# A change to a kernel

A Trainium2 kernel in raw Bass. Each change is traced through the code before it is run; then its result is given, and at the end why.

## The inputs

From the reference program:

~~~python
D_MODEL = 1024
BATCH = 1
SEQ = 512
DEPTH = 2
N_HEADS = 16
HEAD_DIM = D_MODEL // N_HEADS
D_FF = -(-8 * D_MODEL // (3 * 256)) * 256
N_A_LAYERS = DEPTH // 2
N_B_LAYERS = DEPTH - N_A_LAYERS
BLOCK = 128
ROPE_THETA = 10000.0
NORM_EPS = 1e-6
DILATED_BRANCHES = ((128, 1), (512, 4), (2048, 16))
DEPTH_2 = 1
CHUNK = 64
D_SHORT = D_MODEL
D_CONF = D_MODEL
SHORT_K = 3
CONF_K = 31
D_FF_2 = -(-8 * D_MODEL // (3 * 256)) * 256
N_MOD = 6
EPS = 1e-6
LN_EPS = 1e-5
SPLITS = (D_SHORT, 2 * D_SHORT, 3 * D_SHORT,
          3 * D_SHORT + D_CONF, 3 * D_SHORT + 2 * D_CONF,
          3 * D_SHORT + 2 * D_CONF + D_MODEL)
D_IN = 3 * D_SHORT + 2 * D_CONF + 2 * D_MODEL
_drawn_inputs = setup_inputs
def setup_inputs(seed=0):
    out = dict(first_inputs(seed))
    for name, value in second_inputs(seed + 1).items():
        if name != "x":
            out[name + "_2"] = value
    return out
def setup_inputs(seed=0):
    import zlib
    import numpy as np
    out = dict(_drawn_inputs(seed))
    spreads = {}
    factors = {'norm_mix': 3.285,
     'norm_kv': 8.0,
     'norm_ffn': 2.92,
     'norm_final': 2.728,
     'norm_mix_g_2': 3.016,
     'conv_conf_b_2': 27.103,
     'conf_ln_g_2': 51.937,
     'conf_ln_b_2': 183.037,
     'norm_ffn_g_2': 3.701}
    for name, (base, spread) in spreads.items():
        noise = np.random.default_rng([zlib.crc32(name.encode()), seed]).standard_normal(out[name].shape)
        drawn = base * np.exp(spread * noise) if base else spread * noise
        out[name] = __import__('jax').numpy.asarray(drawn.astype(out[name].dtype))
    for name, factor in factors.items():
        out[name] = (out[name] * factor).astype(out[name].dtype)
    return out
~~~

## The kernel

This version passes the check below. Parts that the changes do not touch are left out, as marked.

~~~python
from contextlib import ExitStack
import numpy as np
import concourse.bass as bass
from concourse import mybir
F32 = mybir.dt.float32
F32R = mybir.dt.float32r
BF16 = mybir.dt.bfloat16
ALU = mybir.AluOpType
ACT = mybir.ActivationFunctionType
P = 128
SEQ = 512
D = 1024
KD = D // P
HEADS = 16
HD = 64
# ... lines 16 to 18 left out
PARTS = (8, 8, 6)
# ... lines 20 to 23 left out
BLK = 128
NB = SEQ // BLK
NEG = -1e30
U_QKV = (0, 50)
U_WO = (12, 62)
U_FFN = (16, 66, 140)
U_CONF, U_SHORT, U_GA, U_GB, U_CO, U_OUT = 100, 108, 120, 128, 132, 136
# ... lines 31 to 40 stand in the diff
    0, 8, 16, 24, 32, 40, 48, 56, 64, 72, 80, 88, 96, 104)
V_SW = V_ADA + 48
V_CW = V_SW + KD * SHORT_K
V_ALL = V_CW + KD * CONF_K
# ... lines 45 to 56 left out
    half = HD // 2
# ... lines 58 to 80 left out
def wait_apart(eng, sem, value, passed):
    eng.wait_ge(sem, value)
    if not isinstance(value, int):
        eng.sem_inc(passed, 1)
def loop(eng, lo, hi, body, peel=False):
# ... lines 86 to 90 left out
def build_program(nc, x_t, const_d, vec_d, stream, ada_w, out_t):
    with ExitStack() as ctx:
        def sb(name, shape, dt=F32, stack=ctx):
            return stack.enter_context(nc.sbuf_tensor(name, shape, dt))
        def sem(name):
            return ctx.enter_context(nc.semaphore(name))
        h = sb("h", [P, KD, SEQ])
        xh, xl = sb("xh", [P, KD, SEQ], F32R), sb("xl", [P, KD, SEQ], F32R)
# ... lines 99 to 102 left out
        con = sb("con", [P, C_ALL])
        vec = sb("vec", [P, V_ALL])
        ntri, nones = sb("ntri", [P, P], F32R), sb("nones", [P, P], F32R)
        idb, maskb = sb("idb", [P, P], BF16), sb("maskb", [P, P], BF16)
        rstd = sb("rstd", [P, SEQ])
        ssum = sb("ssum", [P, SEQ])
        sq = [sb(f"sq{s}", [P, SEQ]) for s in range(2)]
# ... lines 110 to 133 stand in the diff
            aprod = sb("aprod", [P, KD, P], F32, r)
            asum = [sb(f"asum{s}", [P, P], F32, r) for s in range(2)]
        PADC = CONF_K - 1
        PADS = SHORT_K - 1
        cin = sb("cin", [P, KD, PADC + SEQ])
        acc = sb("acc", [P, KD, SEQ])
# ... lines 140 to 149 stand in the diff
        w_hi, w_lo = sem("w_hi"), sem("w_lo")
        used = sem("used")
        evac = [sem("evac0"), sem("evac1")]
        consts = sem("consts")
        cs_ready = sem("cs_ready")
        ss_clear = sem("ss_clear")
        sq_ready, sq_added = sem("sq_ready"), sem("sq_added")
# ... lines 157 to 163 left out
        x_hi, x_lo = sem("x_hi"), sem("x_lo")
        x2_hi, x2_lo = sem("x2_hi"), sem("x2_lo")
        z_done, z_abs, z_exp, z_ln = sem("z_done"), sem("z_abs"), sem("z_exp"), sem("z_ln")
        sp_ready, sp_hi, sp_lo, cum = sem("sp_ready"), sem("sp_hi"), sem("sp_lo"), sem("cum")
        w_exp = sem("w_exp")
        pv_done = sem("pv_done")
        qk_hi, qk_lo = sem("qk_hi"), sem("qk_lo")
        v_tr, v_nat = sem("v_tr"), sem("v_nat")
        perm, rot = sem("perm"), sem("rot")
# ... lines 173 to 179 stand in the diff
        ada_fold, ada_sum, ada_mm = sem("ada_fold"), sem("ada_sum"), sem("ada_mm")
        modc_ready, gmc_ready, y_ready = sem("modc_ready"), sem("gmc_ready"), sem("y_ready")
        padded = sem("padded")
# ... lines 183 to 189 left out
        passed = sem("passed")
        block = ctx.enter_context(nc.Block())
        def f32(ap):
            return ap.bitcast(F32)
# ... lines 194 to 197 left out
        ident = con[:, C_ID:C_ID + P]
        ones = con[:, C_ONE:C_ONE + P]
        ssum2 = con[:, C_COUNT:C_COUNT + SEQ]
        Q_IN, Q_FFN0, Q_MID, Q_FFN1, Q_FIN, Q_VAR, Q_FFN2, Q_OUT = range(8)
        S_IN, S_FFN0, S_MID, S_FFN1, S_FIN, S_MIX2, S_MEAN, S_VAR, S_FFN2, S_OUT = range(10)
# ... lines 203 to 249 left out
        def _(eng):
# ... lines 251 to 261 left out
            def residual(u0, rnd, gains=None, gains2=None, gains_sq=None, last=False):
                def pair(u):
                    for s in range(2):
# ... lines 265 to 274 left out
                        if gains_sq is not None:
                            wait_apart(eng, sq2_added, n + 1, passed)
                            eng.activation(tmp[s][:, :], tile(h, n), ACT.Square,
                                           scale=col(vec, gains_sq + n)).then_inc(sq2_ready, 1)
# ... lines 279 to 282 left out
            def attention(layer):
                base = PAIRS * layer
                def slot(i, par, gemm=True, attn=True):
                    p = 2 * i + par
                    a, gp = p - 1, p + base
                    def step(j):
                        g = 3 * par + j
                        return U_QKV[layer] + 3 * i + g // 2, g % 2
                    def split(j):
# ... lines 292 to 376 stand in the diff
                    slot(i + 1, 0)
                slot(PAIRS // 2 - 1, 1)
                slot(PAIRS // 2, 0, gemm=False)
            def ffn(which, hid, last):
                u, f = U_FFN[which], FT * which
                for part, nt in enumerate(PARTS):
# ... lines 383 to 439 left out
                    def step(j):
                        g = 3 * par + j
                        return U_SHORT + 3 * i + g // 2, g % 2
# ... lines 443 to 495 left out
        def _(eng):
            def split_lo(u, s):
                if isinstance(u, int) and u >= U_END:
                    return
                eng.wait_ge(w_hi, 2 * u + s + 1)
                eng.tensor_tensor(wl[s][:, :, :], raw[s][:, :, :], f32(wh[s][:, :, :]), ALU.subtract).then_inc(w_lo, 1)
# ... lines 502 to 525 left out
            def statistic(idx, eps, between=None):
                r = idx - (idx > S_MEAN)
                eng.wait_ge(stat, idx + 1)
                eng.tensor_scalar(var4[:, :], O[:, 0:NB], 1.0 / D, eps, ALU.mult, ALU.add).then_inc(var_ready, 1)
                eng.wait_ge(root_ready, r + 1)
                eng.tensor_tensor(tmp[0][:, :].rearrange("p (b t) -> p b t", b=NB),
                                  ident.unsqueeze(1).to_broadcast([P, NB, P]),
                                  root4[:, :].unsqueeze(2).to_broadcast([P, NB, P]), ALU.mult).then_inc(diag_ready, 1)
                if between is not None:
                    split_lo(*between)
                eng.wait_ge(spread, r + 1)
                eng.tensor_copy(rstd[:, :], O[:, :]).then_inc(rstd_ready, 1)
            def attention(layer):
                base = PAIRS * layer
                def slot(i, par, gemm=True, attn=True):
                    p = 2 * i + par
                    a, gp = p - 1, p + base
# ... lines 543 to 549 stand in the diff
                            wait(eng, qk_lo, 2 * gp)
                        else:
                            wait(eng, v_tr, gp)
                        if j == 0:
                            eng.scalar_tensor_tensor(qkv[j][:, :], G[s][:, :], HD ** -0.5, rstd[:, :], ALU.mult,
# ... lines 555 to 639 stand in the diff
                    slot(i + 1, 0)
                slot(PAIRS // 2 - 1, 1)
                slot(PAIRS // 2, 0, gemm=False)
            def ffn(which, last):
                u, f = U_FFN[which], FT * which
                for part, nt in enumerate(PARTS):
                    def hidden(v):
                        n = v - u
                        if which < 2:
                            eng.wait_ge(used, 2 * v + 1)
                            wait(eng, silu, n + f)
                            eng.tensor_tensor(gs[:, :], G[0][:, :], rstd[:, :], ALU.mult).then_inc(evac[0], 1)
# ... lines 652 to 696 left out
            def conv_end(t):
# ... lines 698 to 701 left out
                eng.scalar_tensor_tensor(tile(acc, t), tile(acc, t), col(vec, V_CB + t), tmp[0][:, :], ALU.add,
                                         ALU.add).then_inc(u_ready, 1)
# ... lines 704 to 707 left out
            eng.wait_ge(in_con, 16)
            for dst, c in ((ntri, C_NTRI), (nones, C_NONE), (idb, C_ID), (maskb, C_MASK)):
                eng.tensor_copy(dst[:, :], con[:, c:c + P]).then_inc(consts, 1)
            statistic(S_IN, EPS)
            eng.wait_ge(rstd_ready, 1)
            attention(0)
            residual(U_WO[0], x_before=KD, gains=V_FFN0)
# ... lines 715 to 720 stand in the diff
            residual(U_WO[1], x_before=3 * KD, gains=V_FFN1)
# ... lines 722 to 730 stand in the diff
            def diagonal():
                eng.tensor_tensor(tmp[0][:, :].rearrange("p (b t) -> p b t", b=NB),
                                  ident.unsqueeze(1).to_broadcast([P, NB, P]),
                                  root4[:, :].unsqueeze(2).to_broadcast([P, NB, P]), ALU.mult).then_inc(diag_ready, 1)
            def output(n):
                eng.scalar_tensor_tensor(h[:, n, :], h[:, n, :], vec[:, V_FIN + n:V_FIN + n + 1], rstd[:, :],
                                         ALU.mult, ALU.mult).then_inc(y_ready, 1)
            eng.wait_ge(stat, S_MIX2 + 1)
            eng.tensor_scalar(var4[:, :], O[:, 0:NB], 1.0 / D, EPS, ALU.mult, ALU.add).then_inc(var_ready, 1)
            eng.tensor_scalar(mean4[:, :], O[:, NB:2 * NB], 1.0 / D, None, ALU.mult).then_inc(sum2_ready, 1)
# ... lines 741 to 783 left out
                    def step(j):
                        g = 3 * par + j
                        return U_SHORT + 3 * i + g // 2, g % 2
# ... lines 787 to 887 left out
        def _(eng):
# ... lines 889 to 895 left out
            def add_round(rnd, second=False):
                with eng.Fori(0, KD // 2) as i:
                    for s in range(2):
                        add_square(s, 2 * i + s + 8 * rnd)
                        if second:
                            eng.wait_ge(sq2_ready, 2 * i + s + 1)
                            eng.wait_ge(sq2_added, 2 * i + s + 2)
                            eng.tensor_tensor(ssum2, ssum2, tmp[s][:, :], ALU.add).then_inc(sq2_added, 1)
            def inverse_root(idx, cleared):
                eng.wait_ge(var_ready, idx + 1)
                eng.tensor_tensor(root4[:, :], var4[:, :], mhalf[:, 0:1].to_broadcast([P, NB]), ALU.pow)\
                   .then_inc(root_ready, 1)
                clear(cleared)
            def attention(layer):
                base = PAIRS * layer
                def slot(i, par, gemm=True, attn=True):
                    p = 2 * i + par
# ... lines 913 to 919 stand in the diff
                        eng.tensor_tensor(qkv[j][:, :], qkv[j][:, :], con[:, C_COS:C_COS + SEQ],
                                          ALU.mult).then_inc(roped_c, 1)
                        eng.wait_ge(roped_c, 2 * p + j + 1)
                        eng.tensor_tensor(qkv[j][:, :], qkv[j][:, :], tmp[j][:, :], ALU.add).then_inc(roped, 1)
                    if layer == 0:
                        if gemm:
                            lo(qh, ql, 0)
# ... lines 927 to 1036 left out
        def _(eng):
# ... lines 1038 to 1052 left out
            def both(u, src_h, src_l, ready, before):
                for k in range(KD):
                    for s in range(2):
                        product(u, s, src_h, src_l, ready, before, ks=[k])
            def statistic(ready, count, total=ssum, at=0):
                eng.wait_ge(ready, count)
                for b in range(NB):
                    mm = eng.matmul(O[:, at + b:at + b + 1], total[:, BLK * b:BLK * b + BLK], ones[:, 0:1], start=True, stop=True)
                mm.then_inc(stat, 1)
            def spread_root(idx):
                eng.wait_ge(diag_ready, idx - (idx > S_MEAN) + 1)
                eng.matmul(O[:, :], ones, tmp[0][:, :], start=True, stop=True).then_inc(spread, 1)
            def attention(layer):
                base = PAIRS * layer
                x_before = 2 * KD * layer
                def slot(i, par, gemm=True, attn=True):
                    p = 2 * i + par
                    a, gp, ap = p - 1, p + base, 1 - par
                    def step(j):
                        g = 3 * par + j
                        return U_QKV[layer] + 3 * i + g // 2, g % 2
                    def project(lo, hi):
                        if not gemm:
                            for m in range(lo * 14 // 24, hi * 14 // 24):
                                product(U_WO[layer], m // 7, yh, yl, o_lo, base, ks=[m % 7])
                            return
                        for j in range(3):
                            ks = range(max(lo - 8 * j, 0), min(hi - 8 * j, 8))
                            u, s = step(j)
                            if len(ks) == 0:
                                continue
                            if layer == 1 and j > 0:
# ... lines 1085 to 1232 stand in the diff
                    slot(i + 1, 0)
                slot(PAIRS // 2 - 1, 1)
                slot(PAIRS // 2, 0, gemm=False)
            def modulation(j, s):
                eng.wait_ge(ada_sum, j + 1)
                eng.matmul(col(M, j), asum[s][:, :], ones[:, 0:1], start=True, stop=True).then_inc(ada_mm, 1)
# ... lines 1239 to 1315 left out
    g, u, at = tiles(gate), tiles(up), 0
# ... lines 1317 to 1330 left out
    turn = lambda *ts: np.stack(ts, 1).reshape(-1, P, KD, P)
# ... lines 1332 to 1364 left out
~~~

## The check

Each version is built for the chip and then run in the instruction-level simulator with its race detector on. The run must end, and the outputs must be finite and agree with the reference within bounds. A version can fail by a data race, a semaphore race, a deadlock, NaN or inf, wrong values, a read of memory that it has not written, or a refusal by the build. The simulator fills memory that was never written with NaN and refuses most reads of bytes that still belong to an earlier tile.

## Change 1, to the kernel above

~~~diff
--- before.py
+++ after.py
@@ -31,10 +31,14 @@
 ADA_TILES = PARTS[0] + KD + PARTS[1]
 assert ADA_TILES * 2 == 48
 U_END = U_FFN[2] + (2 * FT + len(PARTS) * KD) // 2
-CHUNKS = ((0, 384), (384, 768), (768, 1280))
-OFF_K = {3: 0, 2: 128, 1: 384, 0: 768}
 OFF_Q = {0: 0, 1: 128, 2: 384, 3: 768}
 TRI = 1280
+BANKS = 5
+TURNS = ((2, 1), (1, 3), (3, 2), (0, 0))
+def key_strip(hh, b):
+    return {0: (3 + hh, 0), 1: (1 - hh, 0), 2: (2, 256 * hh), 3: (1 - hh, 384)}[b]
+def query_strip(hh, b):
+    return key_strip(hh, NB - 1 - b)
 C_ID, C_ONE, C_NTRI, C_NONE, C_MASK, C_PERM, C_COS, C_SIN, C_COUNT = 0, 128, 256, 384, 512, 640, 768, 1280, 1792
 C_ALL = C_COUNT + TRI
 V_MIX0, V_MIX1, V_KV, V_FFN0, V_FFN1, V_FIN, V_MIX2, V_CB, V_LG, V_LB, V_FFN2, V_FIN2, V_C, V_ADA = (
@@ -110,24 +114,21 @@
         tmp = [sb(f"tmp{s}", [P, SEQ]) for s in range(2)]
         modc = sb("modc", [P, 48])
         cs = sb("cs", [P, KD])
-        small = sb("small", [P, 16])
+        small = sb("small", [P, 32])
         var4, root4 = sb("var4", [P, NB]), sb("root4", [P, NB])
         mean4 = sb("mean4", [P, NB])
         gmc = sb("gmc", [P, 16])
         mhalf = sb("mhalf", [P, 1])
         with ExitStack() as r:
-            sph, spl, wa = sb("sph", [P, TRI], F32R, r), sb("spl", [P, TRI], F32R, r), sb("wa", [P, TRI], F32, r)
+            sph, spl = [sb(n, [P, BANKS, SEQ], F32R, r) for n in ("sph", "spl")]
         with ExitStack() as r:
             ma, sgb = sb("ma", [P, KD, SEQ], F32, r), sb("sgb", [P, KD, SEQ], F32, r)
         x2h, x2l = sb("x2h", [P, KD, SEQ], F32R), sb("x2l", [P, KD, SEQ], F32R)
         with ExitStack() as r:
-            qh = [sb(f"qh{i}", [P, SEQ], F32R, r) for i in range(2)]
-            ql = [sb(f"ql{i}", [P, SEQ], F32R, r) for i in range(2)]
-            kh = [sb(f"kh{i}", [P, SEQ], F32R, r) for i in range(2)]
-            kl = [sb(f"kl{i}", [P, SEQ], F32R, r) for i in range(2)]
+            qh, ql, kh, kl = [sb(n, [P, SEQ], F32R, r) for n in ("qh", "ql", "kh", "kl")]
             qkv = [sb(f"qkv{i}", [P, SEQ], F32, r) for i in range(3)]
-            vn = [sb(f"vn{i}", [P, NB, P], F32, r) for i in range(2)]
-            ez, sp = sb("ez", [P, TRI], F32, r), sb("sp", [P, TRI], F32, r)
+            vn = sb("vn", [P, NB, P], F32, r)
+            ez, sp = [sb(n, [P, BANKS, SEQ], F32, r) for n in ("ez", "sp")]
         with ExitStack() as r:
             gs, us, si, af = [sb(n, [P, SEQ], F32, r) for n in ("gs", "us", "si", "af")]
             araw = [sb(f"araw{s}", [P, KD, P], F32, r) for s in range(2)]
@@ -140,10 +141,9 @@
         csb, sgt = sb("csb", [P, SEQ]), sb("sgt", [P, SEQ])
         cv = sb("cv", [P, PADS + SEQ])
         G = [ctx.enter_context(nc.psum_tensor(f"G{s}", [P, SEQ], F32)) for s in range(2)]
-        Z = [ctx.enter_context(nc.psum_tensor(f"Z{s}", [P, SEQ], F32)) for s in range(3)]
+        Z = [ctx.enter_context(nc.psum_tensor(f"Z{s}", [P, SEQ], F32)) for s in range(BANKS)]
         O = ctx.enter_context(nc.psum_tensor("O", [P, SEQ], F32))
-        T = ctx.enter_context(nc.psum_tensor("T", [P, SEQ], F32))
-        M = ctx.enter_context(nc.psum_tensor("M", [P, SEQ], F32))
+        M = Z[BANKS - 1]
         in_vec, in_con = sem("in_vec"), sem("in_con")
         in_h = [sem(f"in_h{n}") for n in range(KD)]
         landed = [sem("landed0"), sem("landed1")]
@@ -173,7 +173,8 @@
         roped_c, roped = sem("roped_c"), sem("roped")
         o_hi, o_lo = sem("o_hi"), sem("o_lo")
         zmax, zneg, p_exp, rden = sem("zmax"), sem("zneg"), sem("p_exp"), sem("rden")
-        den_diag, p_tr = sem("den_diag"), sem("p_tr")
+        half_bank = sem("half_bank")
+        p_norm, p_tr = sem("p_norm"), sem("p_tr")
         p_cp_a, p_cp_d = sem("p_cp_a"), sem("p_cp_d")
         silu, a_raw, a_hi, a_lo = sem("silu"), sem("a_raw"), sem("a_hi"), sem("a_lo")
         ada_land = [sem("ada_land0"), sem("ada_land1")]
@@ -292,85 +293,82 @@
                         if gemm:
                             u, s = step(j)
                             split_hi(u + 1, s)
-                    def scores_a(hh):
-                        n = 3 * (2 * a + hh)
-                        for c, (lo, hi) in enumerate(CHUNKS):
+                    def scores_a(chunks):
+                        n = BANKS * a
+                        for c in chunks:
                             eng.wait_ge(z_done, n + c + 1)
-                            eng.activation(ez[:, lo:hi], Z[c][:, 0:hi - lo], ACT.Abs).then_inc(z_abs, 1)
-                        for c, (lo, hi) in enumerate(CHUNKS):
+                            eng.activation(ez[:, c, :], Z[c][:, :], ACT.Abs).then_inc(z_abs, 1)
+                        for c in chunks:
                             eng.wait_ge(z_abs, n + c + 1)
-                            eng.activation(ez[:, lo:hi], ez[:, lo:hi], ACT.Exp, scale=-1.0).then_inc(z_exp, 1)
-                        for c, (lo, hi) in enumerate(CHUNKS):
+                            eng.activation(ez[:, c, :], ez[:, c, :], ACT.Exp, scale=-1.0).then_inc(z_exp, 1)
+                        for c in chunks:
                             eng.wait_ge(z_exp, n + c + 1)
-                            eng.activation(ez[:, lo:hi], ez[:, lo:hi], ACT.Ln, bias=1.0).then_inc(z_ln, 1)
-                    def weights_a(hh):
-                        n = 3 * (2 * a + hh)
-                        for c, (lo, hi) in enumerate(CHUNKS):
-                            eng.wait_ge(cum, n + c + 1)
-                            eng.activation(wa[:, lo:hi], Z[c][:, 0:hi - lo], ACT.Exp).then_inc(w_exp, 1)
+                            eng.activation(ez[:, c, :], ez[:, c, :], ACT.Ln, bias=1.0).then_inc(z_ln, 1)
+                    def weights_a(chunks):
+                        for c in chunks:
+                            eng.wait_ge(cum, BANKS * a + c + 1)
+                            eng.activation(ez[:, c, :], Z[c][:, :], ACT.Exp).then_inc(w_exp, 1)
                     def exp_b(hh):
                         eng.wait_ge(zneg, 2 * a + hh + 1)
                         for b in range(NB):
-                            o, w = OFF_Q[b], BLK * (b + 1)
-                            eng.activation(ez[:, o:o + w], sp[:, o:o + w], ACT.Exp, bias=small[:, 4 + b:5 + b],
-                                           accum_out=small[:, 8 + b:9 + b]).then_inc(p_exp, 1)
-                    def copy_b(hh):
-                        for c in (0, 2):
-                            lo, hi = CHUNKS[c]
-                            eng.wait_ge(p_tr, 3 * (2 * a + hh) + c + 1)
-                            eng.activation(sp[:, lo:hi], Z[c][:, 0:hi - lo], ACT.Copy).then_inc(p_cp_a, 1)
+                            c, o = query_strip(hh, b)
+                            w = BLK * (b + 1)
+                            at = 16 * hh + b
+                            eng.activation(ez[:, c, o:o + w], sp[:, c, o:o + w], ACT.Exp, bias=small[:, at + 4:at + 5],
+                                           accum_out=small[:, at + 8:at + 9]).then_inc(p_exp, 1)
+                    def copy_b(c, turn):
+                        eng.wait_ge(p_tr, BANKS * a + turn)
+                        eng.activation(sp[:, c, :], Z[c][:, :], ACT.Copy).then_inc(p_cp_a, 1)
                     def copy_hi(dst, j):
                         if layer == 0:
                             u, s = step(j)
                             eng.wait_ge(evac[s], u + 1)
                         else:
                             eng.wait_ge(roped, 2 * p + j + 1)
-                        eng.activation(dst[par][:, :], qkv[j][:, :], ACT.Copy).then_inc(qk_hi, 1)
+                        eng.activation(dst[:, :], qkv[j][:, :], ACT.Copy).then_inc(qk_hi, 1)
                     def values():
                         eng.wait_ge(v_tr, gp)
-                        eng.activation(vn[1 - par][:, :, :].rearrange("p b d -> p (b d)"), T[:, :],
-                                       ACT.Copy).then_inc(v_nat, 1)
+                        eng.activation(vn[:, :, :].rearrange("p b d -> p (b d)"), O[:, :], ACT.Copy).then_inc(v_nat, 1)
                     def out_hi():
-                        wait_apart(eng, pv_done, 2 * gp, passed)
+                        wait_apart(eng, pv_done, gp, passed)
                         eng.activation(tile(yh, a), O[:, :], ACT.Copy).then_inc(o_hi, 1)
                     if layer == 0:
                         if attn:
-                            scores_a(0)
+                            scores_a((0, 1, 2))
+                            values()
+                            scores_a((3, 4))
                         split(0)
                         if attn:
-                            weights_a(0)
-                            values()
+                            weights_a((0, 1, 2))
                         if gemm:
                             copy_hi(qh, 0)
                         if attn:
-                            scores_a(1)
+                            weights_a((3, 4))
                         split(1)
-                        if gemm:
-                            copy_hi(kh, 1)
-                        if attn:
-                            weights_a(1)
-                        split(2)
-                        if attn:
-                            out_hi()
-                    else:
-                        if attn:
-                            exp_b(0)
-                            values()
-                        split(0)
-                        if attn:
-                            copy_b(0)
-                        if gemm:
-                            copy_hi(qh, 0)
-                        if attn:
-                            exp_b(1)
-                        split(1)
-                        if attn:
-                            copy_b(1)
-                        split(2)
                         if gemm:
                             copy_hi(kh, 1)
                         if attn:
                             out_hi()
+                        split(2)
+                    else:
+                        if attn:
+                            values()
+                            exp_b(0)
+                        split(0)
+                        if attn:
+                            exp_b(1)
+                            copy_b(1, 1)
+                        if gemm:
+                            copy_hi(qh, 0)
+                        if attn:
+                            copy_b(2, 3)
+                            copy_b(4, 5)
+                        split(1)
+                        if attn:
+                            out_hi()
+                        if gemm:
+                            copy_hi(kh, 1)
+                        split(2)
                 slot(0, 0, attn=False)
                 with eng.Fori(0, PAIRS // 2 - 1) as i:
                     slot(i, 1)
@@ -543,7 +541,10 @@
                     def step(j):
                         g = 3 * par + j
                         return U_QKV[layer] + 3 * i + g // 2, g % 2
-                    def project(j):
+                    def split_step(j):
+                        u, s = step(j)
+                        split_lo(u + 1, s)
+                    def project(j, split=True):
                         u, s = step(j)
                         eng.wait_ge(used, 2 * u + s + 1)
                         if j < 2:
@@ -555,85 +556,88 @@
                                                      ALU.mult).then_inc(evac[s], 1)
                         else:
                             eng.tensor_tensor(qkv[j][:, :], G[s][:, :], rstd[:, :], ALU.mult).then_inc(evac[s], 1)
-                        split_lo(u + 1, s)
-                    def scores_a(hh):
-                        n = 3 * (2 * a + hh)
-                        for chunks in ((0, 1), (2,)):
-                            for c in chunks:
-                                lo, hi = CHUNKS[c]
-                                eng.wait_ge(z_ln, n + c + 1)
-                                eng.scalar_tensor_tensor(sp[:, lo:hi], Z[c][:, 0:hi - lo], 0.0, ez[:, lo:hi], ALU.max,
-                                                         ALU.add).then_inc(sp_ready, 1)
-                            for c in chunks:
-                                lo, hi = CHUNKS[c]
-                                eng.wait_ge(sp_ready, n + c + 1)
-                                eng.tensor_copy(sph[:, lo:hi], sp[:, lo:hi]).then_inc(sp_hi, 1)
-                            for c in chunks:
-                                lo, hi = CHUNKS[c]
-                                eng.wait_ge(sp_hi, n + c + 1)
-                                eng.tensor_tensor(spl[:, lo:hi], sp[:, lo:hi], f32(sph[:, lo:hi]),
-                                                  ALU.subtract).then_inc(sp_lo, 1)
+                        if split:
+                            split_step(j)
+                    def scores_a(chunks):
+                        n = BANKS * a
+                        for c in chunks:
+                            eng.wait_ge(z_ln, n + c + 1)
+                            eng.scalar_tensor_tensor(sp[:, c, :], Z[c][:, :], 0.0, ez[:, c, :], ALU.max,
+                                                     ALU.add).then_inc(sp_ready, 1)
+                        for c in chunks:
+                            eng.wait_ge(sp_ready, n + c + 1)
+                            eng.tensor_copy(sph[:, c, :], sp[:, c, :]).then_inc(sp_hi, 1)
+                        for c in chunks:
+                            eng.wait_ge(sp_hi, n + c + 1)
+                            eng.tensor_tensor(spl[:, c, :], sp[:, c, :], f32(sph[:, c, :]),
+                                              ALU.subtract).then_inc(sp_lo, 1)
                     def maxima_b(hh):
                         n = 2 * a + hh
                         for b in range(NB):
-                            o, w = OFF_Q[b], BLK * (b + 1)
-                            c = (0, 0, 1, 2)[b]
-                            z0 = o - CHUNKS[c][0]
-                            wait_apart(eng, z_done, 3 * (2 * (gp - 1) + hh) + c + 1, passed)
-                            eng.tensor_tensor_reduce(sp[:, o:o + w], Z[c][:, z0:z0 + w],
-                                                     con[:, C_COUNT + o:C_COUNT + o + w], 1.0, -3e38, ALU.add,
-                                                     ALU.max, small[:, b:b + 1]).then_inc(zmax, 1)
+                            c, o = query_strip(hh, b)
+                            w, at = BLK * (b + 1), C_COUNT + OFF_Q[b]
+                            wait_apart(eng, z_done, BANKS * (gp - 1) + c + 1, passed)
+                            eng.tensor_tensor_reduce(sp[:, c, o:o + w], Z[c][:, o:o + w], con[:, at:at + w], 1.0, -3e38,
+                                                     ALU.add, ALU.max, small[:, 16 * hh + b:16 * hh + b + 1])\
+                               .then_inc(zmax, 1)
                         eng.wait_ge(zmax, NB * n + NB)
-                        eng.tensor_scalar(small[:, 4:8], small[:, 0:4], -1.0, None, ALU.mult).then_inc(zneg, 1)
-                    def inverse_b(hh):
+                        eng.tensor_scalar(small[:, 16 * hh + 4:16 * hh + 8], small[:, 16 * hh:16 * hh + 4], -1.0, None,
+                                          ALU.mult).then_inc(zneg, 1)
+                    def normalise_b(hh):
                         n = 2 * a + hh
                         eng.wait_ge(p_exp, NB * n + NB)
-                        eng.reciprocal(small[:, 12:16], small[:, 8:12]).then_inc(rden, 1)
+                        eng.reciprocal(small[:, 16 * hh + 12:16 * hh + 16], small[:, 16 * hh + 8:16 * hh + 12])\
+                           .then_inc(rden, 1)
                         eng.wait_ge(rden, n + 1)
-                        eng.tensor_tensor(sq[hh][:, :].rearrange("p (b t) -> p b t", b=NB),
-                                          ident.unsqueeze(1).to_broadcast([P, NB, P]),
-                                          small[:, 12:16].unsqueeze(2).to_broadcast([P, NB, P]),
-                                          ALU.mult).then_inc(den_diag, 1)
-                    def copy_b(hh):
-                        lo, hi = CHUNKS[1]
-                        eng.wait_ge(p_tr, 3 * (2 * a + hh) + 2)
-                        eng.tensor_copy(sp[:, lo:hi], Z[1][:, 0:hi - lo]).then_inc(p_cp_d, 1)
+                        for b in range(NB):
+                            c, o = query_strip(hh, b)
+                            w, at = BLK * (b + 1), 16 * hh + 12 + b
+                            eng.tensor_scalar(ez[:, c, o:o + w], ez[:, c, o:o + w], small[:, at:at + 1], None,
+                                              ALU.mult).then_inc(p_norm, 1)
+                    def copy_b(c, turn):
+                        eng.wait_ge(p_tr, BANKS * a + turn)
+                        eng.tensor_copy(sp[:, c, :], Z[c][:, :]).then_inc(p_cp_d, 1)
                     def rotate(j):
                         eng.wait_ge(perm, 2 * p + j + 1)
-                        eng.tensor_tensor(tmp[j][:, :], T[:, :], con[:, C_SIN:C_SIN + SEQ], ALU.mult).then_inc(rot, 1)
+                        eng.tensor_tensor(tmp[j][:, :], (O, Z[4])[j][:, :], con[:, C_SIN:C_SIN + SEQ],
+                                          ALU.mult).then_inc(rot, 1)
                     def out_lo():
                         eng.wait_ge(o_hi, gp)
                         eng.tensor_tensor(tile(yl, a), O[:, :], f32(tile(yh, a)), ALU.subtract).then_inc(o_lo, 1)
                     if layer == 0:
                         if attn:
-                            scores_a(0)
+                            scores_a((0, 1, 2))
+                            scores_a((3, 4))
                         if gemm:
                             project(0)
                             project(1)
                         if attn:
-                            scores_a(1)
+                            out_lo()
                         if gemm:
                             project(2)
                     else:
                         if attn:
                             maxima_b(0)
-                            inverse_b(0)
-                        if gemm:
-                            project(0)
+                            maxima_b(1)
+                        if gemm:
+                            project(0, False)
+                        if attn:
+                            normalise_b(0)
+                        if gemm:
                             rotate(0)
+                            split_step(0)
                         if attn:
-                            copy_b(0)
-                            maxima_b(1)
-                            inverse_b(1)
-                        if gemm:
-                            project(1)
+                            copy_b(3, 2)
+                            normalise_b(1)
+                            copy_b(0, 4)
+                        if gemm:
+                            project(1, False)
+                            split_step(1)
                             rotate(1)
                         if attn:
-                            copy_b(1)
+                            out_lo()
                         if gemm:
                             project(2)
-                    if attn:
-                        out_lo()
                 slot(0, 0, attn=False)
                 with eng.Fori(0, PAIRS // 2 - 1) as i:
                     slot(i, 1)
@@ -715,6 +719,9 @@
             statistic(S_FFN0, EPS, between=(U_FFN[0] + 1, 0))
             eng.wait_ge(rstd_ready, 2)
             ffn(0, lambda u: residual(u, x_before=2 * KD, gains=V_MIX1, x2_before=0, gains2=V_KV))
+            half = ADA_TILES
+            eng.wait_ge(ada_mm, half)
+            eng.tensor_tensor(modc[:, 0:half], M[:, 0:half], vec[:, V_ADA:V_ADA + half], ALU.add).then_inc(modc_ready, 1)
             statistic(S_MID, EPS)
             eng.wait_ge(rstd_ready, 3)
             attention(1)
@@ -722,9 +729,10 @@
             statistic(S_FFN1, EPS, between=(U_FFN[1] + 1, 0))
             eng.wait_ge(rstd_ready, 4)
             ffn(1, lambda u: residual(u))
-            eng.wait_ge(ada_mm, 48)
-            eng.tensor_tensor(modc[:, :], M[:, 0:48], vec[:, V_ADA:V_ADA + 48], ALU.add).then_inc(modc_ready, 1)
-            eng.wait_ge(modc_ready, 1)
+            eng.wait_ge(ada_mm, 2 * half)
+            eng.tensor_tensor(modc[:, half:2 * half], M[:, half:2 * half], vec[:, V_ADA + half:V_ADA + 2 * half],
+                              ALU.add).then_inc(modc_ready, 1)
+            eng.wait_ge(modc_ready, 2)
             for at, scale, gain in ((0, M_SC1, V_MIX2), (KD, M_SC2, V_FFN2)):
                 eng.scalar_tensor_tensor(gmc[:, at:at + KD], modc[:, scale:scale + KD], 1.0, vec[:, gain:gain + KD],
                                          ALU.add, ALU.mult).then_inc(gmc_ready, 1)
@@ -913,7 +921,7 @@
                     a, gp = p - 1, p + base
                     def lo(dst_h, dst_l, j):
                         eng.wait_ge(qk_hi, 2 * gp + j + 1)
-                        eng.tensor_tensor(dst_l[par][:, :], qkv[j][:, :], f32(dst_h[par][:, :]),
+                        eng.tensor_tensor(dst_l[:, :], qkv[j][:, :], f32(dst_h[:, :]),
                                           ALU.subtract).then_inc(qk_lo, 1)
                     def rotate(j):
                         eng.wait_ge(rot, 2 * p + j + 1)
@@ -1085,148 +1093,148 @@
                                 product(u, s, x2h, x2l, x2_lo, 0, ks=ks)
                             else:
                                 product(u, s, xh, xl, x_lo, x_before, ks=ks)
-                    def scores(hh):
-                        rows = slice(HD * hh, HD * hh + HD)
-                        if hh == 0:
-                            eng.wait_ge(qk_lo, 2 * gp)
-                        for c in range(3):
-                            if hh == 1 and layer == 0:
-                                eng.wait_ge(w_exp, 3 * 2 * a + c + 1)
-                            strips = {0: (3, 2), 1: (1,), 2: (0,)}[c] if layer == 0 else {0: (0, 1), 1: (2,), 2: (3,)}[c]
-                            for m, b in enumerate(strips):
-                                blk = slice(BLK * b, BLK * b + BLK)
-                                if layer == 0:
-                                    o = OFF_K[b] - CHUNKS[c][0]
+                    def masks():
+                        for c, places in enumerate(((0, 384), (0, 384), (0, 256), (0,), (0,))):
+                            for m, o in enumerate(places):
+                                eng.matmul(Z[c][:, o:o + BLK], idb[:, :], maskb[:, :], start=m == 0, stop=False,
+                                           skip_group_check=True)
+                    def scores():
+                        eng.wait_ge(qk_lo, 2 * gp)
+                        if layer == 0:
+                            masks()
+                        st, mv = ((kh, kl), (qh, ql)) if layer == 0 else ((qh, ql), (kh, kl))
+                        for turn in TURNS:
+                            for x, y in ((0, 0), (0, 1), (1, 0)):
+                                for hh, b in enumerate(turn):
+                                    rows = slice(HD * hh, HD * hh + HD)
                                     w = SEQ - BLK * b
-                                    out = Z[c][:, o:o + w]
-                                    st, mv = (kh[ap], kl[ap]), (qh[ap], ql[ap])
-                                    cols = slice(BLK * b, SEQ)
-                                else:
-                                    o = OFF_Q[b] - CHUNKS[c][0]
-                                    w = BLK * (b + 1)
-                                    out = Z[c][:, o:o + w]
-                                    st, mv = (qh[ap], ql[ap]), (kh[ap], kl[ap])
-                                    cols = slice(0, w)
-                                for x, y in ((0, 0), (0, 1), (1, 0)):
-                                    mm = eng.matmul(out, st[x][rows, blk], mv[y][rows, cols],
-                                                    start=(m == 0 and x == 0 and y == 0), stop=False,
-                                                    skip_group_check=True)
-                                if layer == 0:
-                                    mm = eng.matmul(out[:, 0:BLK], idb[:, :], maskb[:, :], start=False, stop=False,
-                                                    skip_group_check=True)
-                            mm.then_inc(z_done, 1)
-                    def cumulate(hh):
-                        n = 3 * (2 * a + hh)
-                        for c, strips in enumerate(((3, 2), (1,), (0,))):
-                            eng.wait_ge(sp_lo, n + c + 1)
-                            for b in strips:
-                                o = OFF_K[b] - CHUNKS[c][0]
-                                for later in range(b, NB):
-                                    w = SEQ - BLK * later
-                                    at = o + BLK * (later - b)
-                                    for part in (sph, spl):
-                                        mm = eng.matmul(Z[c][:, at:at + w], (ntri if later == b else nones)[:, :],
-                                                        part[:, OFF_K[later]:OFF_K[later] + w], start=False,
-                                                        stop=False, skip_group_check=True)
+                                    c, o = key_strip(hh, b)
+                                    if layer == 0:
+                                        blk, cols = slice(BLK * b, BLK * b + BLK), slice(BLK * b, SEQ)
+                                    else:
+                                        blk, cols = slice(w - BLK, w), slice(0, w)
+                                    if (b, hh, x, y) == (2, 1, 0, 0):
+                                        eng.wait_ge(half_bank, gp)
+                                    first = layer == 1 and x == 0 and y == 0 and (b < 2 or (b, hh) == (2, 0))
+                                    mm = eng.matmul(Z[c][:, o:o + w], st[x][rows, blk], mv[y][rows, cols], start=first,
+                                                    stop=False, skip_group_check=True)
+                                    if x == 1 and (b == 0 or b == 3 or (b, hh) == (2, 1)):
+                                        mm.then_inc(z_done, 1)
+                                    elif x == 1 and b == 2:
+                                        mm.then_inc(half_bank, 1)
+                    def suffix(hh, b, later):
+                        c, o = key_strip(hh, b)
+                        cl, ol = key_strip(hh, later)
+                        w, at = SEQ - BLK * later, o + BLK * (later - b)
+                        for part in (sph, spl):
+                            mm = eng.matmul(Z[c][:, at:at + w], (ntri if later == b else nones)[:, :],
+                                            part[:, cl, ol:ol + w], start=False, stop=False, skip_group_check=True)
+                        return mm
+                    def cumulate_near():
+                        eng.wait_ge(sp_lo, BANKS * a + 3)
+                        for hh in (1, 0):
+                            for b, later in ((3, 3), (1, 1), (1, 2), (1, 3)):
+                                mm = suffix(hh, b, later)
                             mm.then_inc(cum, 1)
+                        for hh in (0, 1):
+                            for later in (2, 3):
+                                mm = suffix(hh, 2, later)
+                        mm.then_inc(cum, 1)
+                    def cumulate_far():
+                        for hh in (0, 1):
+                            eng.wait_ge(sp_ready, BANKS * a + 4 + hh)
+                            for later in (1, 2, 3):
+                                suffix(hh, 0, later)
+                        for hh in (0, 1):
+                            eng.wait_ge(sp_lo, BANKS * a + 4 + hh)
+                            suffix(hh, 0, 0).then_inc(cum, 1)
                     def transpose_b(hh):
-                        eng.wait_ge(den_diag, 2 * a + hh + 1)
-                        for c, strips in enumerate(((3, 2), (1,), (0,))):
-                            for b in strips:
-                                for q in range(b, NB):
-                                    o = OFF_K[b] - CHUNKS[c][0] + BLK * (q - b)
-                                    at = OFF_Q[q] + BLK * b
-                                    mm = eng.matmul(Z[c][:, o:o + BLK], ez[:, at:at + BLK], sq[hh][:, BLK * q:BLK * q + BLK],
-                                                start=True, stop=True)
-                            mm.then_inc(p_tr, 1)
-                    def weighted(hh):
-                        rows = slice(HD * hh, HD * hh + HD)
-                        n = 2 * a + hh
-                        if hh == 0:
-                            eng.wait_ge(v_nat, gp)
+                        eng.wait_ge(zneg, 2 * a + 2)
+                        eng.wait_ge(p_norm, NB * (2 * a + hh) + NB)
+                        for b in ((1, 3, 0, 2), (2, 1, 3, 0))[hh]:
+                            c, o = key_strip(hh, b)
+                            for q in range(b, NB):
+                                cq, oq = query_strip(hh, q)
+                                at = oq + BLK * b
+                                mm = eng.transpose(Z[c][:, o + BLK * (q - b):o + BLK * (q - b) + BLK],
+                                                   ez[:, cq, at:at + BLK], ident)
+                            if b == 3 or b == 0 or (b, hh) == (2, 1):
+                                mm.then_inc(p_tr, 1)
+                    def weighted():
+                        eng.wait_ge(v_nat, gp)
                         for b in (3, 2, 1, 0):
                             if layer == 0:
-                                eng.wait_ge(w_exp, 3 * n + (3, 2, 1, 1)[b])
-                            elif b == 1:
-                                eng.wait_ge(p_cp_d, n + 1)
-                            else:
-                                eng.wait_ge(p_cp_a, 2 * n + (2, 0, 1, 1)[b])
+                                eng.wait_ge(w_exp, BANKS * a + (5, 3, 3, 2)[b])
+                            elif b == 3:
+                                eng.wait_ge(rot, 2 * p + gemm)
+                                eng.wait_ge(p_cp_a, 3 * a + 1)
+                                eng.wait_ge(p_cp_d, 2 * a + 2)
+                            elif b != 1:
+                                eng.wait_ge(p_cp_a, 3 * a + (3, 0, 2)[b])
                             w = SEQ - BLK * b
-                            src = (wa if layer == 0 else sp)[:, OFF_K[b]:OFF_K[b] + w]
-                            mm = eng.matmul(O[rows, BLK * b:SEQ], vn[ap][:, b, rows], src, start=b == 3, stop=b == 0,
-                                            skip_group_check=True)
+                            for hh in range(2):
+                                rows = slice(HD * hh, HD * hh + HD)
+                                c, o = key_strip(hh, b)
+                                mm = eng.matmul(O[rows, BLK * b:SEQ], vn[:, b, rows], (ez if layer == 0 else sp)[:, c, o:o + w],
+                                                start=b == 3, stop=b == 0, skip_group_check=True)
                         mm.then_inc(pv_done, 1)
                     def values():
                         u, s = step(-1)
                         eng.wait_ge(evac[s], u + 1)
-                        if layer == 1:
-                            eng.wait_ge(rot, 2 * p)
                         for b in range(NB):
-                            mm = eng.transpose(T[:, BLK * b:BLK * b + BLK], qkv[2][:, BLK * b:BLK * b + BLK], ident)
+                            mm = eng.transpose(O[:, BLK * b:BLK * b + BLK], qkv[2][:, BLK * b:BLK * b + BLK], ident)
                         mm.then_inc(v_tr, 1)
                     def swap(j):
                         u, s = step(j)
                         eng.wait_ge(evac[s], u + 1)
                         if j == 0:
                             wait(eng, v_nat, gp)
-                        else:
-                            eng.wait_ge(rot, 2 * p + 1)
-                        eng.matmul(T[:, :], con[:, C_PERM:C_PERM + P], qkv[j][:, :], start=True, stop=True)\
+                        eng.matmul((O, Z[4])[j][:, :], con[:, C_PERM:C_PERM + P], qkv[j][:, :], start=True, stop=True)\
                            .then_inc(perm, 1)
-                    if layer == 0:
-                        if attn:
-                            scores(0)
-                        if attn:
-                            project(0, 8)
-                        else:
-                            both(U_QKV[0], xh, xl, x_lo, 0)
-                            eng.wait_ge(in_con, 16)
-                            eng.wait_ge(consts, 4)
-                            statistic(sq_added, KD)
-                            spread_root(S_IN)
-                            project(16, 24)
-                            return
+                    if layer == 0 and attn:
+                        scores()
+                        project(0, 2)
+                        values()
+                        project(2, 12)
+                        cumulate_near()
+                        project(12, 14)
+                        cumulate_far()
+                        project(14, 18)
+                        weighted()
+                        project(18, 24)
+                    elif layer == 0:
+                        both(U_QKV[0], xh, xl, x_lo, 0)
+                        eng.wait_ge(in_con, 16)
+                        eng.wait_ge(consts, 4)
+                        statistic(sq_added, KD)
+                        spread_root(S_IN)
+                        project(16, 24)
+                    elif attn:
+                        project(0, 4)
+                        scores()
+                        values()
+                        project(4, 10)
+                        if gemm:
+                            swap(0)
+                        project(10, 12)
+                        transpose_b(0)
+                        project(12, 15)
+                        transpose_b(1)
+                        project(15, 17)
+                        weighted()
+                        if gemm:
+                            swap(1)
+                        project(17, 24)
+                    else:
+                        project(0, 8)
+                        statistic(sq_added, KD * (Q_MID + 1))
                         project(8, 10)
-                        if attn:
-                            cumulate(0)
-                            values()
-                        project(10, 12)
-                        if attn:
-                            scores(1)
-                            weighted(0)
-                        project(12, 22)
-                        if attn:
-                            cumulate(1)
-                        project(22, 24)
-                        if attn:
-                            weighted(1)
-                    else:
-                        project(0, 4)
-                        if attn:
-                            scores(0)
-                            values()
-                        project(4, 8)
-                        if not attn:
-                            statistic(sq_added, KD * (Q_MID + 1))
-                        project(8, 10)
-                        if not attn:
-                            spread_root(S_MID)
-                        if attn:
-                            transpose_b(0)
-                        if gemm:
-                            swap(0)
-                        project(10, 14)
-                        if attn:
-                            weighted(0)
-                            scores(1)
-                        project(14, 20)
-                        if attn:
-                            transpose_b(1)
-                        if gemm:
-                            swap(1)
-                        project(20, 24)
-                        if attn:
-                            weighted(1)
+                        spread_root(S_MID)
+                        swap(0)
+                        project(10, 17)
+                        eng.wait_ge(modc_ready, 1)
+                        swap(1)
+                        project(17, 24)
                 slot(0, 0, attn=False)
                 with eng.Fori(0, PAIRS // 2 - 1) as i:
                     slot(i, 1)
~~~

### Trace

1. Hunks in order.
- Constants: `BANKS = 5`, `TURNS`, `key_strip`, `query_strip`; `CHUNKS` and `OFF_K` go.
- SBUF: `small` goes to 32 columns; `sph`, `spl`, `ez`, `sp` become [5, 512]; `wa` goes; `qh, ql, kh, kl, vn` become single buffers.
- PSUM: `Z` has five banks, `T` goes, `M = Z[4]`.
- Semaphores: `half_bank` and `p_norm` come in, `den_diag` goes.
- ACT, DVE and GpSimd attention are re-ordered; `modc` is computed in two halves; PE gets `masks`, `scores`, `suffix`, `cumulate_near`, `cumulate_far`, `transpose_b`, `weighted`, and `swap` into `O` or `Z[4]`.

2. Space. PSUM: 2 G + 5 Z + 1 O = 8 banks. The q/k region was 16384+6144+4096+10240 = 36864 B; now 8192+6144+2048+20480 = 36864 B. `sph`+`spl` = 20480 B, below the 32768 B of `ma`+`sgb` that shares the place. `small` adds 64 B. It fits as before.

3. Strips. Bank 0: head 1, key 1 (0:384) and key 3 (384:512). Bank 1: the same for head 0. Bank 2: key 2 of both heads, 256 each. Banks 3 and 4: key 0 of heads 0 and 1. No overlap, and every column is filled.

4. Does `z_done` count c+1 mean bank c? Turn (2,1): banks 2 and 0, only `half_bank` rises. Turn (1,3): head 1 b=3 ends bank 0, count 1. Turn (3,2): head 0 b=3 ends bank 1, count 2; head 1 b=2 ends bank 2, count 3. Turn (0,0): counts 4 and 5. The order is right. Layer 1 waits `BANKS * (gp - 1) + c + 1`; at p=1, gp=9 gives 40+c+1, and layer 0 left 8·5=40.

5. Can the two row tiles (64 rows each) meet in one bank? The Trainium skill's PSUM page says two TensorE writes from different row tiles into one bank × quadrant collide. Only bank 2 takes both heads. Before head 1's first product stands `eng.wait_ge(half_bank, gp)`; the increment sits on head 0's last product. It rises once a slot, so gp=1, 8, 9, 16 all match. Masks, suffixes and transposes use all 128 rows.

6. Start flags. Layer 0: each bank's first mask starts and clears the bits; the second mask overwrites; scores add on mask columns and overwrite elsewhere. Layer 1: starts at b=0, b=1 and (2,0); b=3 follows b=1 in its bank, and (2,1) follows (2,0), on disjoint columns with clear bits. `blk = slice(w - BLK, w)` is query block 3-b, matching `query_strip`.

7. Layer 0 cumulation. Near waits `sp_lo` 5a+3, so DVE has read banks 0 to 2. `for hh in (1, 0)` gives cum 1 for bank 0, cum 2 for bank 1, then bank 2. Far writes bank 3+hh after `sp_ready` 5a+4+hh, which is exactly the DVE read of that bank; its sources `later` 1..3 are the near strips. The diagonal waits `sp_lo` 4+hh. Weights into `ez[c]` wait `cum`, after `sp_ready` read `ez[c]`. `weighted` waits (5,3,3,2)[b]: b=3 needs banks 0,1; b=2 bank 2; b=0 banks 3,4. All are covered, and 5 also frees every bank for the next slot's masks.

8. Single q/k buffers: can `copy_hi(qh, 0)` overwrite while `scores()` reads? Layer 0 waits evac, which follows `used` of step 0, whose last product comes after `scores()` on PE. MATMULs complete in program order. Layer 1 runs scores after project(0,4), before the end of step 0, and waits `roped`, later still. GpSimd's `ql` follows `qk_hi`. `vn` is rewritten after `v_tr`, whose transposes follow the former `weighted`.

9. `O` now holds values, the rotation and the output. `values()` waits evac of step(-1); DVE, a strict FIFO, issues `out_lo` and `rotate(0)` before `project(2)`, so their reads are over. `swap(0)` waits `v_nat`. `weighted` waits `v_nat`, and in layer 1 `rot` 2p+gemm: 2p+1 is `rotate(0)`, and at p=8 it is 16, which eight slots gave. `out_hi` waits `pv_done` gp, one increment a slot; `out_lo` waits `o_hi`.

10. `Z[4]` in layer 1. `swap(1)` follows `weighted`, which waited `p_cp_a` 3a+3, the copy of bank 4. The next `scores()` waits `qk_lo` 2gp, which passes through roped and `rotate(1)`. In slot 0, `modc_ready` 1 stands before `swap(1)`.

11. Transposes. Head 0 order 1,3,0,2: p_tr 1 = bank 1, 2 = bank 3. Head 1 order 2,1,3,0: 3 = bank 2, 4 = bank 0, 5 = bank 4. Copies (1,1), (2,3), (4,5) and (3,2), (0,4) match. Overwriting Z waits `zneg` 2a+2, both heads' maxima. Overwriting `sp` follows exp: for ACT and DVE alike the chain p_exp → p_norm → p_tr holds. `weighted` b=3 reads banks 1,0 after p_cp_a 1 and p_cp_d 2; b=2 waits p_cp_a 2; b=0 waits 3.

12. `small` is split per head at 16hh; `rden` is awaited before the scalars are read. Each head makes four `p_norm`, matching `NB * (2 * a + hh) + NB`.

13. Cycle in layer 1? PE: swap(0) needs DVE project(0), which needs z_done and used 0, both earlier. transpose 0 needs normalise 0, needing exp 0. DVE `split_step(0)` needs ACT split(0), placed before exp 1. transpose 1 needs exp 1 and normalise 1, which follows copy_b(3,2). project(15,17) ends step 1, letting DVE project(1) go; `split_step(1)` needs ACT split(1), after copy_b(4,5), with p_tr 5 issued already. swap(1), rotate(1), out_hi, copy_hi(kh) follow. No cycle.

14. Cycle in layer 0? ACT `values()` needs PE values after project(0,2), whose weights were split in the former slot. Project(14,18) touches step 2, needing split(0) and DVE project(0), which wait nothing later. In the last slot, products of `U_WO` use k ≤ 6, and `o_lo` has 7 by then. No cycle.

15. Modulation. `ADA_TILES` = 24; DVE waits ada_mm 24 and 48 and reads columns 0:24, then 24:48. Each layer's attention reads of bank 4 end before the round that follows that layer. Each start clears bits, not data. Waits on `modc_ready` in unprinted lines, the DMA waits that guard `araw` (now over `qkv` and `vn`), and other users of removed names cannot be checked.

16. Weighing. No printed line gives a fault. The riskiest new access is the shared bank 2, closed by `eng.wait_ge(half_bank, gp)`; next is `Z[4]` under `swap(1)`, closed by `p_cp_a` and `modc_ready`. What remains is the unprinted aliasing. The forecast is a pass.

Verdict before the run: it passes the check (chance of passing: 78 in 100).

### Result

The version passed the check. It also gave the right result on a Trainium2 chip.

## Why change 1 passed

A near version failed with a data race:

~~~text
PsumBankConflict: PSUM bank conflict (core 0): PE WRITE(Z2) and the earlier PE WRITE(Z2) both use PSUM bank 4, partitions 0-31, and nothing orders them: the earlier instruction is PE instruction #90 and engine PE is only synchronized with PE instructions through #53. PSUM collision: two Tensor Engine matmuls from different row tiles (stationary operands at SBUF partitions 0 and 64, tiling mode 64x128) write the same PSUM bank quadrant (partitions 0-127 and 0-127) without ordering. The PE array runs different row tiles of one tiling mode concurrently; on trn2 this is NRT error 1004 (PSUM_COLLISION) at 4 or more fp32 columns per matmul and silently wrong sums at 1-2 columns.
[cut]
~~~

From that version to this one:

~~~diff
--- before.py
+++ after.py
@@ -174,4 +174,5 @@
         o_hi, o_lo = sem("o_hi"), sem("o_lo")
         zmax, zneg, p_exp, rden = sem("zmax"), sem("zneg"), sem("p_exp"), sem("rden")
+        half_bank = sem("half_bank")
         p_norm, p_tr = sem("p_norm"), sem("p_tr")
         p_cp_a, p_cp_d = sem("p_cp_a"), sem("p_cp_d")
@@ -607,6 +608,5 @@
                         if attn:
                             scores_a((0, 1, 2))
-                            scores_a((3,))
-                            scores_a((4,))
+                            scores_a((3, 4))
                         if gemm:
                             project(0)
@@ -1114,4 +1114,6 @@
                                     else:
                                         blk, cols = slice(w - BLK, w), slice(0, w)
+                                    if (b, hh, x, y) == (2, 1, 0, 0):
+                                        eng.wait_ge(half_bank, gp)
                                     first = layer == 1 and x == 0 and y == 0 and (b < 2 or (b, hh) == (2, 0))
                                     mm = eng.matmul(Z[c][:, o:o + w], st[x][rows, blk], mv[y][rows, cols], start=first,
@@ -1119,4 +1121,6 @@
                                     if x == 1 and (b == 0 or b == 3 or (b, hh) == (2, 1)):
                                         mm.then_inc(z_done, 1)
+                                    elif x == 1 and b == 2:
+                                        mm.then_inc(half_bank, 1)
                     def suffix(hh, b, later):
                         c, o = key_strip(hh, b)
@@ -1137,8 +1141,9 @@
                                 mm = suffix(hh, 2, later)
                         mm.then_inc(cum, 1)
+                    def cumulate_far():
                         for hh in (0, 1):
+                            eng.wait_ge(sp_ready, BANKS * a + 4 + hh)
                             for later in (1, 2, 3):
                                 suffix(hh, 0, later)
-                    def cumulate_far():
                         for hh in (0, 1):
                             eng.wait_ge(sp_lo, BANKS * a + 4 + hh)
~~~

Bank 2 is the only score bank that both heads write. `key_strip` gives `(2, 256 * hh)` and `rows` is `slice(HD * hh, HD * hh + HD)`, so head 0's products come from stationary rows 0 to 63 and head 1's from rows 64 to 127.

The deciding rule is on the Trainium skill's PSUM page and in the message: different row tiles must not write one PSUM bank at the same time, and software must order them. Disjoint columns do not help, and the checker does not accept program order on PE as that order.

The passing version orders them. Head 0's last product carries `mm.then_inc(half_bank, 1)`, and head 1 starts bank 2 behind `eng.wait_ge(half_bank, gp)`. The count rises once per slot with attention: 1 to 8 in layer 0, 9 to 16 in layer 1.

The near version lacks the semaphore, the wait and the increment. Its run stopped on two PE writes of Z2 from partitions 0 and 64, with PE synchronized only through #53 while the earlier write was #90. The pair is likely head 0's last and head 1's first product in bank 2.

Eight score matmuls on other banks stand between those two in program order. Whether they would overlap on a chip was not run for the near version.

The trace in hindsight. The forecast was right. Step 5 decided it: it asked whether two row tiles meet in one bank, found that only bank 2 takes both heads, and closed it with the wait on `half_bank`, the line that the near version lacks.

Step 1 is false where it says "ACT, DVE and GpSimd attention are re-ordered". The printed GpSimd hunk only drops `[par]` from `dst_l` and `dst_h`. No verdict rested on this.

The other counts hold: 36864 bytes before and after, `z_done` 40 ahead of layer 1, `p_tr` turns 1 to 5 for banks 1, 3, 2, 0, 4. Step 15 left the `araw` loads and any unprinted `modc_ready` waits open; the simulator pass and the right result on the chip show no fault there.

To carry over. When a change packs products with 64-row stationary operands at partitions 0 and 64, in one tiling mode, into one PSUM bank quadrant, check for a wait or an explicit drain between the two row tiles' writes; issue order on PE and disjoint columns do not satisfy the rule.
